# A change to a kernel

A Trainium2 kernel in raw Bass. Each change is traced through the code before it is run; then its result is given, and at the end why.

## The inputs

From the reference program:

~~~python
D_MODEL = 1024
BATCH = 1
SEQ = 1024
DEPTH = 1
DEC_BATCH = 8
DEC_SEQ = 16
PAST_LEN = 512
CHUNK = 64
N_META = 16
HEAD_DIM = 64
FOX_HEADS = 8
SWA_HEADS = 8
SWA_KV_HEADS = 2
WINDOW = 128
WINDOW_CHUNKS = WINDOW // CHUNK
SWA_BUF = min(WINDOW, PAST_LEN)
D_FF = 4 * D_MODEL
ROPE_THETA = 10000.0
Q_BLOCK = 128
EPS = 1e-6
FORGET_BIAS_INIT = 3.0
FOX_W = FOX_HEADS * HEAD_DIM
SWA_QW = SWA_HEADS * HEAD_DIM
SWA_KVW = SWA_KV_HEADS * HEAD_DIM
IN_SIZES = (FOX_W, FOX_W, FOX_W, FOX_HEADS, SWA_QW, SWA_KVW, SWA_KVW, D_MODEL, D_MODEL)
D_IN = sum(IN_SIZES)
kernel_name = "fox_swa_sink_meta_streaming_encoder_step"
_drawn_inputs = setup_inputs
def setup_inputs(seed: int = 0) -> dict:
    key = jax.random.key(seed)
    ks = jax.random.split(key, 20)
    nrm = lambda k, shape, scale: jax.random.normal(k, shape, jnp.float32) * scale
    return {
        'x_prompt': nrm(ks[0], (BATCH, SEQ, D_MODEL), 1.0),
        'x_sample': nrm(ks[1], (DEC_BATCH, DEC_SEQ, D_MODEL), 1.0),
        'cache_fox_k': nrm(ks[2], (DEPTH, DEC_BATCH, PAST_LEN, FOX_HEADS, HEAD_DIM), 1.0),
        'cache_fox_v': nrm(ks[3], (DEPTH, DEC_BATCH, PAST_LEN, FOX_HEADS, HEAD_DIM), 1.0),
        'cache_fox_logf': jax.nn.log_sigmoid(FORGET_BIAS_INIT + nrm(ks[4], (DEPTH, DEC_BATCH, PAST_LEN, FOX_HEADS), 1.0)),
        'cache_swa_k': nrm(ks[5], (DEPTH, DEC_BATCH, SWA_BUF, SWA_KV_HEADS, HEAD_DIM), 1.0),
        'cache_swa_v': nrm(ks[6], (DEPTH, DEC_BATCH, SWA_BUF, SWA_KV_HEADS, HEAD_DIM), 1.0),
        'meta_tokens': nrm(ks[7], (N_META, D_MODEL), 1.0),
        'w_in': nrm(ks[8], (DEPTH, D_MODEL, D_IN), D_MODEL ** -0.5),
        'b_forget': FORGET_BIAS_INIT + nrm(ks[9], (DEPTH, FOX_HEADS), 0.1),
        'attn_sinks': nrm(ks[10], (DEPTH, SWA_HEADS), 0.5),
        'w_o_fox': nrm(ks[11], (DEPTH, FOX_W, D_MODEL), FOX_W ** -0.5),
        'w_o_swa': nrm(ks[12], (DEPTH, SWA_QW, D_MODEL), SWA_QW ** -0.5),
        'w_out': nrm(ks[13], (DEPTH, D_MODEL, D_MODEL), D_MODEL ** -0.5),
        'g_pre_mix': 1.0 + nrm(ks[14], (DEPTH, D_MODEL), 0.05),
        'g_post_mix': 1.0 + nrm(ks[15], (DEPTH, D_MODEL), 0.05),
        'g_pre_mlp': 1.0 + nrm(ks[16], (DEPTH, D_MODEL), 0.05),
        'g_post_mlp': 1.0 + nrm(ks[17], (DEPTH, D_MODEL), 0.05),
        'w_up': nrm(ks[18], (DEPTH, D_MODEL, D_FF), D_MODEL ** -0.5),
        'w_down': nrm(ks[19], (DEPTH, D_FF, D_MODEL), D_FF ** -0.5),
    }
def setup_inputs(seed=0):
    import zlib
    import numpy as np
    out = dict(_drawn_inputs(seed))
    spreads = {}
    factors = {'attn_sinks': 8.0}
    for name, (base, spread) in spreads.items():
        noise = np.random.default_rng([zlib.crc32(name.encode()), seed]).standard_normal(out[name].shape)
        drawn = base * np.exp(spread * noise) if base else spread * noise
        out[name] = __import__('jax').numpy.asarray(drawn.astype(out[name].dtype))
    for name, factor in factors.items():
        out[name] = (out[name] * factor).astype(out[name].dtype)
    return out
~~~

## The kernel

This version passes the check below. Parts that the changes do not touch are left out, as marked.

~~~python
from contextlib import ExitStack
import concourse.bass as bass
from concourse import mybir
P = 128
F32 = mybir.dt.float32
F32R = mybir.dt.float32r
ALU = mybir.AluOpType
ACT = mybir.ActivationFunctionType
AX_X = mybir.AxisListType.X
D = 1024
KT = D // P
META, SEQ, STREAMS, NEW = 16, 1024, 8, 16
PAST, SBUF_WIN = 512, 128
SAMPLE = STREAMS * NEW
TOK = SEQ + SAMPLE
NT = META + TOK
KEYS = META + SEQ
S0 = KEYS
HEADS, DH = 8, 64
# ... lines 20 to 41 left out
ITEMS = 64
GROUPS = ITEMS // 2
STEPS = ITEMS + 3
KVB = [P * j for j in range(9)] + [KEYS]
def u_q(p):
    return 3 * p + 1
# ... lines 48 to 55 left out
def fox_w(i):
    return META + P * (i + 1)
# ... lines 58 to 80 left out
TURN, V_ROUND, K_ROUND, HI = {}, {}, {}, {}
# ... lines 82 to 102 left out
SWA_PRE, HI_PRE = number_rounds()
SWA_RB = SWA_PRE + 4
# ... lines 105 to 110 left out
        self.slot = b % 2
        self.nth = b // 2 + (per // 2) * it if per else b // 2
def layer(nc, I, O, scratch):
    o_scr, sig_scr, h_scr = scratch
    keep = ExitStack()
    with keep:
        def sb(name, shape, dt=F32, ctx=keep):
            return ctx.enter_context(nc.sbuf_tensor(name, shape, dt))
        def sem(name):
            return keep.enter_context(nc.semaphore(name))
        gb = [keep.enter_context(nc.psum_tensor(f"gb{c}", [P, 512], F32)) for c in range(3)]
        sc = [keep.enter_context(nc.psum_tensor(f"sc{c}", [P, 512], F32)) for c in range(2)]
        tp = [keep.enter_context(nc.psum_tensor(f"tp{c}", [P, 512], F32)) for c in range(2)]
        po = keep.enter_context(nc.psum_tensor("po", [P, 512], F32))
# ... lines 125 to 129 left out
        ident = sb("ident", [P, P])
# ... lines 131 to 136 left out
        mx, nm, ssum, rinv = small[:, 0:12], small[:, 12:16], small[:, 16:20], small[:, 20:24]
# ... lines 138 to 165 left out
        A2 = ExitStack()
        nA = [None, sb("nA1", [P, NT], ctx=A2)]
        kk = [sb(f"kk{s}", [P, KEYS], F32R, A2) for s in range(2)]
        qs = [sb(f"qs{s}", [P, 1024], F32R, A2) for s in range(2)]
        A0 = ExitStack()
        lz, le, lw_, ll, ld = (sb(f"lf{c}", [8, NT], ctx=A0) for c in range(5))
        lone, cum_lf = sb("lone", [8, KEYS], ctx=A0), sb("cum_lf", [8, KEYS], ctx=A0)
        A0.close()
# ... lines 174 to 180 stand in the diff
        nB = sb("nB", [P, NT], ctx=A2)
        nC = sb("nC", [P, NT], ctx=A2)
        oT = osT_rl[:, 0:SEQ]
        sh = u[0][:, 512:912]
        A2.close()
        A3 = ExitStack()
        kc, vc, kw, vw = ([None, None] for _ in range(4))
        qz = sb("qz", [P, 640], ctx=A3)
        qzs = sb("qzs", [P, P], ctx=A3)
        kc[1], vc[1] = sb("kc1", [P, 4 * 512], ctx=A3), sb("vc1", [P, 4 * 512], ctx=A3)
        kw[1], vw[1] = sb("kw1", [P, P], ctx=A3), sb("vw1", [P, P], ctx=A3)
        KcT = sb("KcT", [P, 4 * 512], ctx=A3)
        KwT = sb("KwT", [P, P], ctx=A3)
        kvn = sb("kvn", [P, 10 * NEW], ctx=A3)
        vn = sb("vn", [NEW, 5 * P], ctx=A3)
        Ps = sb("Ps", [P, 5 * P], ctx=A3)
        Pw = sb("Pw", [P, 272], ctx=A3)
        PTs = sb("PTs", [P, 8 * P], ctx=A3)
# ... lines 199 to 205 stand in the diff
        A3.close()
        A2k.close()
        A.close()
# ... lines 209 to 247 left out
        raw_full = [sem(f"raw_full{s}") for s in range(2)]
        w_hi, w_lo = sem("w_hi"), sem("w_lo")
        gemm_done = sem("gemm_done")
        bank_free = [sem(f"bank_free{c}") for c in range(3)]
        tp_full = sem("tp_full")
        tp_free = [sem(f"tp_free{s}") for s in range(2)]
        tp_hi = sem("tp_hi")
        sc_full, sc_free = sem("sc_full"), sem("sc_free")
        cst_in, cst_r, id_in, gpre_in = sem("cst_in"), sem("cst_r"), sem("id_in"), sem("gpre_in")
        x_in = [sem(f"x_in{t}") for t in range(10)]
        g_in, ssq_done, rstd_done, x_chain = sem("g_in"), sem("ssq_done"), sem("rstd_done"), sem("x_chain")
        sq_done, xs_done, x_hi, x_lo = sem("sq_done"), sem("xs_done"), sem("x_hi"), sem("x_lo")
        lf_chain, lf_act, lf_done, cum_out = sem("lf_chain"), sem("lf_act"), sem("lf_done"), sem("cum_out")
        ckb_in = [sem(f"ckb_in{h}") for h in range(2)]
        zero_s, one_set, tail_zero = sem("zero_s"), sem("one_set"), sem("tail_zero")
# ... lines 263 to 269 stand in the diff
        sig_done, sig_out = sem("sig_done"), sem("sig_out")
        rope_sh, rope_a, rope_b = sem("rope_sh"), sem("rope_a"), sem("rope_b")
        vb_kept, qb_kept, kb_out = sem("vb_kept"), sem("qb_kept"), sem("kb_out")
        c_in = [sem(f"c_in{e}") for e in range(2)]
        sam_free, s_stage, s_cs, s_red = sem("sam_free"), sem("s_stage"), sem("s_cs"), sem("s_red")
        s_exp, s_sum, s_scl = sem("s_exp"), sem("s_sum"), sem("s_scl")
        sg_in = [sem(f"sg_in{e}") for e in range(2)]
        o_hi, o_lo, m_sum, m_hi, m_lo = sem("o_hi"), sem("o_lo"), sem("m_sum"), sem("m_hi"), sem("m_lo")
        wo_hi, wo_lo = sem("wo_hi"), [sem(f"wo_lo{e}") for e in range(2)]
        g2_in, g3_in, rv_done = sem("g2_in"), sem("g3_in"), sem("rv_done")
        xr_in = [sem(f"xr_in{e}") for e in range(2)]
        dn_full, dn_free = sem("dn_full"), sem("dn_free")
        hT_full, hT_free, h_hi = sem("hT_full"), [sem(f"hT_free{e}") for e in range(2)], sem("h_hi")
        h_done, hn_done, sq_a, sq_b = sem("h_done"), sem("hn_done"), sem("sq_a"), sem("sq_b")
        h_out = [sem(f"h_out{e}") for e in range(2)]
        u_hi, u_sq, u_lo, d_hi, d_lo = sem("u_hi"), sem("u_sq"), sem("u_lo"), sem("d_hi"), sem("d_lo")
        yn_done, y_done, y_out = sem("yn_done"), [sem(f"y_done{e}") for e in range(2)], sem("y_out")
        def cols_of(w, c0, reg=None, step=0):
            v = w.rearrange("(k p) n -> p k n", p=P)
            cs_ = bass.ds(reg * step + c0, P) if step else slice(c0, c0 + P)
# ... lines 290 to 302 left out
        def hi(act, U, used=None):
# ... lines 304 to 306 left out
            nc.scalar.activation(wh[U.slot][:, :], raw[U.slot][:, :], ACT.Copy).then_inc(w_hi, 1)
        def lo(pool, U):
            pool.wait_ge(w_hi, U.n + 1)
            nc.gpsimd.tensor_tensor(wl[U.slot][:, :], raw[U.slot][:, :], wh[U.slot][:, :].bitcast(F32),
                                    ALU.subtract).then_inc(w_lo, 1)
        def gemm(pe, U, c, cols, between=()):
# ... lines 313 to 333 left out
        def four(bank):
            return bank[:, :].rearrange("p (j n) -> p j n", j=4)
        XROWS = [META] + [P] * 9
        XCOL = [0] + [META + P * t for t in range(9)]
        XSRC = [I["meta_tokens"]] + [I["x_prompt"][0, P * t:P * t + P, :] for t in range(8)] + [
            I["x_sample"].rearrange("b l d -> (b l) d")]
        def norm_sp(sp):
            sp.dma_start(ident[:, :], I["cst"][:, C_ID:C_ID + P]).then_inc(id_in, 16)
# ... lines 342 to 357 left out
        def norm_act(act):
# ... lines 359 to 372 left out
            for t in range(10):
                for later_ in between.get(t, ()):
                    square(later_)
                n, c0 = XROWS[t], XCOL[t]
                for h in range(2):
                    act.wait_ge(tp_full, 2 * t + h + 1)
                    nc.scalar.activation(Xh3[:, 4 * h:4 * h + 4, c0:c0 + n], four(tp[h])[:, :, 0:n],
                                         ACT.Copy).then_inc(x_hi, 1)
# ... lines 381 to 398 left out
        def norm_dve(v):
# ... lines 400 to 402 left out
            for t in range(11):
# ... lines 404 to 415 left out
                if t >= 1:
                    s, n, c0 = t - 1, XROWS[t - 1], XCOL[t - 1]
# ... lines 418 to 444 left out
        class Count:
            def __init__(self, b, per=0, it=0):
                self.slot = b % 2
                self.n = b + per * it if per else b
                self.half = b // 2 + (per // 2) * it if per else b // 2
        def later(base, d):
            return Count(base[0] + d, base[1], base[2])
        def positive(x):
            return not isinstance(x, int) or x > 0
        def round_fill(pe, R, blocks, n=P, m=P):
            if positive(R.half):
                pe.wait_ge(tp_free[R.slot], R.half)
            for j, src in enumerate(blocks):
                last = nc.tensor.transpose(four(tp[R.slot])[0:n, j, 0:m], src, ident[0:m, 0:m])
            last.then_inc(tp_full, 1)
# ... lines 460 to 470 left out
        def part(t, reg, size, c0=0):
# ... lines 472 to 553 left out
        def unit_kept(eng, m):
            for c in range(3):
                eng.wait_ge(bank_free[c], m + 1)
        def q_keep(act, m, c, p):
            a, b = CHUNK_ALL[c]
            if c == 0 and p >= 2:
                act.wait_ge(q_kept, p - 1)
                act.wait_ge(q_lo, 8 * (p - 1))
            gemm_wait(act, Unit(m), c)
            nc.scalar.activation(nA[p % 2][:, a:b], gb[c][:, 0:b - a], ACT.Copy, scale=-SCALE).then_inc(bank_free[c], 1)
        def k_keep(v, m, c, p):
            a, b = CHUNK_ALL[c]
            if c == 0 and p >= 1:
                v.wait_ge(k_kept, p)
                v.wait_ge(k_hi, 2 * p)
                v.wait_ge(tp_full, K_ROUND[p - 1][-1] + 1)
            gemm_wait(v, Unit(m), c)
            nc.vector.tensor_copy(nB[:, a:b], gb[c][:, 0:b - a]).then_inc(bank_free[c], 1)
        def v_keep(v, m, c, p):
            a, b = CHUNK_ALL[c]
            if c == 0 and p >= 1:
                v.wait_ge(v_kept, p)
                v.wait_ge(tp_full, V_ROUND[p - 1][-1] + 1)
            gemm_wait(v, Unit(m), c)
            nc.vector.tensor_copy(nC[:, a:b], gb[c][:, 0:b - a]).then_inc(bank_free[c], 1)
        def vb_keep(v, c):
            a, b = CHUNK_ALL[c]
            if c == 0:
                v.wait_ge(q_kept, 4)
                v.wait_ge(q_hi, 32)
            gemm_wait(v, Unit(U_VB), c)
            nc.vector.tensor_copy(nA[1][:, a:b], gb[c][:, 0:b - a]).then_inc(bank_free[c], 1)
        def gate_act(act, U, c, g):
# ... lines 587 to 589 left out
            nc.scalar.activation(sig[:, 384 * c:384 * c + 384], gb[c][:, 0:384], ACT.Tanh,
                                 scale=0.5).then_inc(bank_free[c], 1)
# ... lines 592 to 599 left out
        def rope_act(act, U, c, m, scale):
            a, b = CHUNK_ALL[c]
            gemm_wait(act, U, c)
            if positive(m):
                act.wait_ge(rope_b, m)
            for h in range(4):
                o = h ^ 1
                nc.scalar.activation(sh[32 * h:32 * h + 32, 0:b - a], gb[c][32 * o:32 * o + 32, 0:b - a],
                                     ACT.Copy, scale=scale).then_inc(rope_sh, 1)
        def rope_dve(v, U, c, m, scale, dst):
            a, b = CHUNK_ALL[c]
            v.wait_ge(rope_sh, m * 4 + 4)
            nc.vector.scalar_tensor_tensor(dst[:, a:b], gb[c][:, 0:b - a], scale, nB[:, a:b],
                                           ALU.mult, ALU.mult).then_inc(bank_free[c], 1)
        def rope_pool(pool, U, c, m, dst):
            a, b = CHUNK_ALL[c]
            pool.wait_ge(rope_sh, m * 4 + 4)
            nc.gpsimd.tensor_tensor(sh[:, 0:b - a], sh[:, 0:b - a], nC[:, a:b], ALU.mult).then_inc(rope_a, 1)
# ... lines 618 to 638 stand in the diff
                act.wait_ge(sc_full, FOX_CH[8 * H - 8])
            unit_kept(act, u_k(H // 2))
            nc.scalar.activation(kk[H % 2][hp, :], nB[hp, 0:KEYS], ACT.Copy).then_inc(k_hi, 1)
        def k_split_dve(v, H):
            hp = slice(DH * (H % 2), DH * (H % 2) + DH)
            lp = slice(DH - DH * (H % 2), P - DH * (H % 2))
            v.wait_ge(k_hi, H + 1)
            nc.vector.tensor_tensor(kk[H % 2][lp, :], nB[hp, 0:KEYS], kk[H % 2][hp, :].bitcast(F32),
                                    ALU.subtract).then_inc(k_lo, 1)
# ... lines 648 to 654 left out
        def fox_scores_pe(pe, n):
            H, i = fox_at(n)
            w, M = fox_w(i), n // 4
            if n % 4 == 0:
                pe.wait_ge(q_lo, 2 * M + 2)
# ... lines 660 to 671 left out
        def fox_max_dve(v, n):
            H, i = fox_at(n)
            us, ms, parts = u[n % 2], 3 * (n % 4), fox_chunks(i)
            if n >= 2:
                v.wait_ge(tp_full, TURN[n - 2][-1] + 1)
            if i == 0:
                v.wait_ge(ckb_in[H % 2], 16 * (H // 2) + 16)
            for j, (a, b) in enumerate(parts):
                C = Count(FOX_CH[n] + j)
# ... lines 681 to 684 left out
                nc.vector.tensor_tensor_reduce(us[:, a:b], sc[C.slot][:, 0:b - a], ckb[H % 2][:, a:b], 1.0, least,
                                               ALU.add, ALU.min, mx[:, ms + j:ms + j + 1]).then_inc(sc_free, 1)
        def fox_exp_act(act, n):
            us, m = u[n % 2][:, 0:fox_w(n % 8)], 3 * (n % 4) + len(fox_chunks(n % 8)) - 1
            act.wait_ge(sc_free, FOX_CH[n + 1])
            nc.scalar.activation(us, us, ACT.Exp, bias=mx[:, m:m + 1], scale=-1.0,
                                 accum_out=ssum[:, n % 4:n % 4 + 1]).then_inc(p_done, 1)
# ... lines 692 to 705 stand in the diff
                pool.wait_ge(tp_full, TURN[n - 2][-1] + 1)
# ... lines 707 to 716 stand in the diff
            if n == 0 and j == 0:
                act.wait_ge(cum_out, 16)
            if n % 2 == 0 and j == 0 and n >= 2:
                act.wait_ge(pv_done, n // 2)
            R = Count(TURN[n][j])
            act.wait_ge(tp_full, R.n + 1)
            nc.scalar.activation(PTh3[:, a:b, x:x + P], four(tp[R.slot])[:, 0:b - a, :], ACT.Copy).then_inc(tp_hi, 1)
        def fox_turned_dve(v, n, j):
            a, b = four_by_four(n % 8 + 2)[j]
            x = P * (n % 2)
            R = Count(TURN[n][j])
            v.wait_ge(tp_hi, HI[R.n])
            nc.vector.tensor_tensor(PTl3[:, a:b, x:x + P], four(tp[R.slot])[:, 0:b - a, :],
                                    PTh3[:, a:b, x:x + P].bitcast(F32), ALU.subtract).then_inc(tp_free[R.slot], 1)
        def fox_values_pe(pe, G):
            H, e = G // 4, G % 4
            rounds_read(pe, [Count(r) for n in (2 * G, 2 * G + 1) for r in TURN[n]])
            if G % 8 == 0:
                rounds_read(pe, [Count(r) for r in V_ROUND[G // 8]])
            if G >= 2:
                pe.wait_ge(o_done, G - 1)
            o = 2 * P * (G % 2)
# ... lines 739 to 744 left out
        def half_act(act, G, done):
            o = 2 * P * (G % 2)
            act.wait_ge(pv_done, G + 1)
            act.wait_ge(o_done, done)
            nc.scalar.activation(tmp[0:DH, :], po[DH:P, o:o + 2 * P], ACT.Copy).then_inc(o_half, 1)
        def fox_out_dve(v, G):
# ... lines 751 to 754 left out
            v.wait_ge(o_half, G + 1)
            nc.vector.tensor_tensor(oT[DH * (H % 2):DH * (H % 2) + DH, 2 * P * e:2 * P * e + 2 * P], po[0:DH, o:o + 2 * P],
                                    tmp[0:DH, :], ALU.add).then_inc(o_done, 1)
        def fox_store_o(sp, H):
            sp.wait_ge(o_done, 4 * H + 4)
# ... lines 760 to 768 left out
        def v_round_act(act, p, r):
# ... lines 770 to 773 left out
            act.wait_ge(tp_full, R.n + 1)
            nc.scalar.activation(Vs4[:, :, 4 * r:b, 0:DH], heads_of(tp[R.slot], 0, b - 4 * r), ACT.Copy).then_inc(tp_hi, 1)
            w = P * len(KVB[4 * r:4 * r + 4])
            nc.scalar.activation(tm[:, 512 * r:512 * r + w], tp[R.slot][:, 0:w], ACT.Copy).then_inc(tp_hi, 1)
        def v_round_dve(v, p, r):
            R, b = Count(V_ROUND[p][r]), min(4 * r + 4, 9)
            v.wait_ge(tp_hi, HI[R.n])
            nc.vector.tensor_tensor(Vs4[:, :, 4 * r:b, DH:P], heads_of(tp[R.slot], 0, b - 4 * r),
                                    Vs4[:, :, 4 * r:b, 0:DH].bitcast(F32), ALU.subtract).then_inc(tp_free[R.slot], 1)
        def k_round_act(act, p, r):
# ... lines 784 to 786 left out
            act.wait_ge(tp_full, R.n + 1)
            w = P * len(KVB[4 * r:4 * r + 4])
            nc.scalar.activation(tm[:, 512 * r:512 * r + w], tp[R.slot][:, 0:w], ACT.Copy).then_inc(tp_free[R.slot], 1)
        def kv_store(sp, p, rounds, p_out, s_out):
# ... lines 791 to 793 left out
            sp.dma_start(part(O[p_out][SEQ:KEYS, :], p, P), tm[0:META, SEQ:SEQ + P]).then_inc(kv_out, 16)
            sp.dma_start(part(O[s_out], p, P), tm[:, 9 * P:10 * P]).then_inc(kv_out, 16)
        def fox_pe(pe):
            for s in range(STEPS):
# ... lines 798 to 802 left out
                if 0 <= n < ITEMS:
                    for j in range(len(TURN[n])):
# ... lines 805 to 808 left out
                if s < ITEMS:
# ... lines 810 to 820 left out
                    k_round_pe(pe, p, t - 5)
                fill_pe(pe, FOX_FILL, FOX_FILL_UNITS, s, at_, fill)
        def fox_act(act):
# ... lines 824 to 829 stand in the diff
                    for j in range(len(TURN[n])):
                        fox_turned_act(act, n, j)
                if s < ITEMS:
                    fox_exp_act(act, s)
                if p < 4 and t in (2, 3):
                    for r in ((0, 1) if t == 2 else (2,)):
# ... lines 836 to 843 stand in the diff
                    if m in GATES:
                        gate_act(act, Unit(m), c, GATES.index(m))
                    elif m == U_KB:
                        rope_act(act, Unit(m), c, c, 1.0)
                    elif m in (u_q(1), u_q(2), u_q(3)):
# ... lines 849 to 851 left out
        def fox_dve(v):
            for s in range(STEPS):
                p, t = divmod(s, 16)
# ... lines 855 to 870 stand in the diff
                    fox_out_dve(v, s // 2 - 2)
                for m, c in FOX_ENDS[s]:
                    if m == U_KB:
# ... lines 874 to 877 left out
                    elif m in (u_v(1), u_v(2), u_v(3)):
                        v_keep(v, m, c, (m - 1) // 3)
                    elif m in (u_k(1), u_k(2), u_k(3)):
                        k_keep(v, m, c, (m - 1) // 3)
        def fox_keep_pool(pool, p, m, sem_, dst, src, sign):
            unit_kept(pool, m)
            nc.gpsimd.tensor_scalar(part(dst, p, P), src[:, S0:S0 + P], sign, None, ALU.mult).then_inc(sem_, 1)
        def fox_pool(pool):
            pool.wait_ge(lf_done, 1)
            for s in range(STEPS):
                p, t = divmod(s, 16)
                if s < ITEMS:
# ... lines 890 to 903 left out
        def fox_sp(sp):
            for s in range(STEPS):
# ... lines 906 to 919 left out
                if s == 58:
                    sp.wait_ge(tp_full, K_ROUND[3][-1] + 1)
# ... lines 922 to 928 left out
        def pre_round_pe(pe, j):
# ... lines 930 to 932 left out
            if j == 2:
                pe.wait_ge(rope_b, 3)
            if j < 3:
                src = [nA[1][:, c:c + P] for c in vb_blocks] + [kbT[:, S0 - P:S0], kbT[:, S0:S0 + P]]
                round_fill(pe, R, src[4 * j:4 * j + 4])
                return
            pe.wait_ge(tp_free[R.slot], R.half)
            for n, c0 in enumerate(KVB):
                last = nc.tensor.transpose(tp[R.slot][:, 8 * n:8 * n + 8], lfq[:, c0:c0 + P], ident[0:8, 0:8])
            last.then_inc(tp_full, 1)
# ... lines 943 to 947 left out
        def pre_act(act):
            act.wait_ge(rope_b, 3)
            for g in range(2):
                gp = slice(DH * g, DH * g + DH)
                nc.scalar.activation(kk[g][gp, :], kbT[gp, 0:KEYS], ACT.Copy).then_inc(k_hi, 1)
            hi(act, Unit(U_VB + 2))
            act.wait_ge(pv_done, GROUPS)
            for c in range(3):
                rope_act(act, Unit(U_QB0), c, 3 + c, -SCALE)
                if c < 2:
# ... lines 958 to 964 stand in the diff
            nc.scalar.activation(lfT[:, :], tp[R.slot][:, 0:80], ACT.Copy).then_inc(tp_free[R.slot], 1)
        def pre_round_act(act, j):
            R = Count(SWA_PRE + j)
            act.wait_ge(tp_full, R.n + 1)
            if j == 0:
                nc.scalar.activation(Vs4[0:META, :, 0:1, 0:DH], heads_of(tp[R.slot], 0, 1)[0:META], ACT.Copy).then_inc(tp_hi, 1)
            a, b = (1, 4) if j == 0 else (0, 4) if j == 1 else (0, 1)
            nc.scalar.activation(Vs4[:, :, 4 * j + a:4 * j + b, 0:DH], heads_of(tp[R.slot], a, b), ACT.Copy).then_inc(tp_hi, 1)
            nc.scalar.activation(vball[:, 512 * j:512 * j + 512], tp[R.slot][:, :], ACT.Copy).then_inc(tp_hi, 1)
        def pre_dve(v):
            for c in range(3):
                vb_keep(v, c)
            for g in range(2):
                gp, lp = slice(DH * g, DH * g + DH), slice(DH - DH * g, P - DH * g)
                v.wait_ge(k_hi, 8 + g + 1)
                nc.vector.tensor_tensor(kk[g][lp, :], kbT[gp, 0:KEYS], kk[g][gp, :].bitcast(F32),
                                        ALU.subtract).then_inc(k_lo, 1)
            for c in range(3):
                rope_dve(v, Unit(U_QB0), c, 3 + c, -SCALE, nA[0])
                if c < 2:
# ... lines 985 to 991 stand in the diff
            if j == 0:
                nc.vector.tensor_tensor(Vs4[0:META, :, 0:1, DH:P], heads_of(tp[R.slot], 0, 1)[0:META],
                                        Vs4[0:META, :, 0:1, 0:DH].bitcast(F32), ALU.subtract).then_inc(vs_done, 1)
            a, b = (1, 4) if j == 0 else (0, 4) if j == 1 else (0, 1)
            nc.vector.tensor_tensor(Vs4[:, :, 4 * j + a:4 * j + b, DH:P], heads_of(tp[R.slot], a, b),
                                    Vs4[:, :, 4 * j + a:4 * j + b, 0:DH].bitcast(F32), ALU.subtract).then_inc(tp_free[R.slot], 1)
        def pre_pool(pool):
            lo(pool, Unit(U_VB + 2))
            unit_kept(pool, U_VB)
            nc.gpsimd.tensor_copy(vbs[:, :], nA[1][:, S0:S0 + P]).then_inc(vb_kept, 1)
            for c in range(3):
                rope_pool(pool, Unit(U_QB0), c, 3 + c, nA[0])
            lo(pool, Unit(U_QB0 + 2))
        def pre_sp(sp):
            load(sp, Unit(U_VB + 4), parts_of(U_VB + 4))
            for j in range(4):
                round_read(sp, Count(SWA_PRE + j))
# ... lines 1009 to 1012 left out
            sp.dma_start(O["fox_f_p"][SEQ:KEYS, :], lfT[0:META, 64:72]).then_inc(kb_out, 16)
            sp.dma_start(O["fox_f_s"], lfT[:, 72:80]).then_inc(kb_out, 16)
# ... lines 1015 to 1046 stand in the diff
            for a, b, c in ((0, META + P, 0),) if i == 0 else ((0, META, 0), (META, META + 2 * P, s0)):
                nc.tensor.matmul(bank[:, a:b], qs[M % 2][:, qc:qc + P], kk[g][:, c:c + b - a], start=True, stop=False)
                last = nc.tensor.matmul(bank[:, a:b], qs[M % 2][:, 512 + qc:512 + qc + P], kk[g][:, c:c + b - a],
                                        start=False, stop=True)
            last.then_inc(sc_full, 1)
        def swa_max_dve(v, n):
            u_, i, h = swa_at(n)
            b, bias = (META + P, T_BAND0) if i == 0 else (META + 2 * P, T_BAND)
            C, ms = Count(SWA_CB + n), 3 * (n % 4)
            if n >= 2:
                v.wait_ge(tp_full, SWA_RB + n - 1)
            v.wait_ge(sc_full, C.n + 1)
            nc.vector.tensor_tensor_reduce(u[n % 2][:, 0:b], sc[C.slot][:, 0:b], cst[:, bias:bias + b], 1.0,
                                           nsink[:, 2 * u_ + h:2 * u_ + h + 1], ALU.add, ALU.min,
                                           mx[:, ms:ms + 1]).then_inc(sc_free, 1)
# ... lines 1062 to 1069 stand in the diff
            us, m = u[n % 2][:, 0:META + P + 1 if i == 0 else META + 2 * P + 1], 3 * (n % 4)
            act.wait_ge(sc_free, SWA_CB + n + 1)
            act.wait_ge(sink_set, n + 1)
            nc.scalar.activation(us, us, ACT.Exp, bias=mx[:, m:m + 1], scale=-1.0,
                                 accum_out=ssum[:, n % 4:n % 4 + 1]).then_inc(p_done, 1)
# ... lines 1075 to 1082 stand in the diff
        def swa_turned_act(act, n):
            a, b, x = swa_place(n)
            R = Count(SWA_RB + n)
            if n % 2 == 0 and n >= 4:
                act.wait_ge(pv_done, GROUPS + n // 2 - 1)
            act.wait_ge(tp_full, R.n + 1)
            nc.scalar.activation(PTh3[:, a:b, x:x + P], four(tp[R.slot])[:, 0:b - a, :], ACT.Copy).then_inc(tp_hi, 1)
        def swa_turned_dve(v, n):
            a, b, x = swa_place(n)
            R = Count(SWA_RB + n)
            v.wait_ge(tp_hi, HI_SWA + n + 1)
            nc.vector.tensor_tensor(PTl3[:, a:b, x:x + P], four(tp[R.slot])[:, 0:b - a, :],
                                    PTh3[:, a:b, x:x + P].bitcast(F32), ALU.subtract).then_inc(tp_free[R.slot], 1)
        def swa_values_pe(pe, G):
            u_, i = G // 8, G % 8
            rounds_read(pe, [Count(SWA_RB + 2 * G), Count(SWA_RB + 2 * G + 1)])
# ... lines 1099 to 1105 stand in the diff
                nc.tensor.matmul(po[:, o:o + 2 * P], vs, PTh3[0:k, b0 + t, :], start=(t == 0), stop=False)
                last = nc.tensor.matmul(po[:, o:o + 2 * P], vs, PTl3[0:k, b0 + t, :], start=False, stop=(t == (1 if i == 0 else 2)))
            last.then_inc(pv_done, 1)
        def swa_out_dve(v, G):
            u_, i = G // 8, G % 8
            o = 2 * P * (G % 2)
            if G == 0:
                v.wait_ge(o_out[0], 16 * 4)
                v.wait_ge(o_out[1], 16 * 4)
            elif i % 4 == 0:
                v.wait_ge(o_out[i // 4], 16 * (4 + u_))
            v.wait_ge(o_half, GROUPS + G + 1)
            for h in range(2):
                nc.vector.tensor_tensor(oT[DH * h:DH * h + DH, P * i:P * i + P], po[0:DH, o + P * h:o + P * h + P],
                                        tmp[0:DH, P * h:P * h + P], ALU.add).then_inc(o_done, 1)
        def swa_store_o(sp, u_, x):
            sp.wait_ge(o_done, GROUPS + 16 * u_ + 8 * x + 8)
            sp.dma_start(o_scr[FOX_W + P * u_:FOX_W + P * u_ + P, 512 * x:512 * x + 512],
# ... lines 1124 to 1146 stand in the diff
                    else:
                        u_ = (m - 17) // 2
# ... lines 1149 to 1166 stand in the diff
                        if c == 0 and u_ == 1:
                            v.wait_ge(vb_kept, 1)
# ... lines 1169 to 1174 stand in the diff
                g, r = (2 * u_ + h) // 4, (2 * u_ + h) % 4
                nc.vector.tensor_scalar(qbs[DH * g:DH * g + DH, P * r:P * r + P], nA[u_ % 2][DH * h:DH * h + DH, S0:S0 + P],
# ... lines 1177 to 1184 stand in the diff
                        rope_pool(pool, Unit(m), c, 3 + 3 * u_ + c, nA[u_ % 2])
                    if c == 2:
# ... lines 1187 to 1194 stand in the diff
                            gate_store(sp, Unit(m), GATES.index(m))
                        if m <= 24:
                            load(sp, Unit(m + 4), parts_of(m + 4))
                if s == 58:
                    sp.wait_ge(rope_b, 15)
                    sp.wait_ge(q_lo, 32 + 4 * 15 + 4)
                    sp.wait_ge(qb_kept, 8)
                    sam_caches(sp, Sam(0, 0))
            swa_store_o(sp, 3, 1)
# ... lines 1204 to 1243 left out
        def sam_pool(pool, it):
            for e in range(2):
# ... lines 1246 to 1255 left out
                for h in range(2):
                    hp = slice(DH * h, DH * h + DH)
# ... lines 1258 to 1261 left out
                    nc.gpsimd.tensor_copy(qz3[hp, :, NEW * h:NEW * h + NEW], b_cols(qTs[hp, :], 4, S.b)).then_inc(s_stage, 1)
                    nc.gpsimd.tensor_copy(qzs4[hp, :, h, :], b_cols(qbs[hp, :], 4, S.b)).then_inc(s_stage, 1)
# ... lines 1264 to 1271 left out
        def sam_rest_pe(pe, S, following):
                e, U = S.e, S.U
                def turn_f():
                    R = S.round(5)
                    pe.wait_ge(tp_free[R.slot], R.half)
                    for t in range(4):
                        last = nc.tensor.transpose(tp[R.slot][0:8, P * t:P * t + P], clf[:, 32 * e + 8 * t:32 * e + 8 * t + 8], ident[:, :])
                    last.then_inc(tp_full, 1)
                def turn_new(R, ks):
                    pe.wait_ge(s_stage, S.b * 8 + 8)
                    pe.wait_ge(tp_free[R.slot], R.half)
                    for t, k in enumerate(ks):
                        last = nc.tensor.transpose(tp[R.slot][0:NEW, P * t:P * t + P], kvn[:, NEW * k:NEW * k + NEW], ident[:, :])
                    last.then_inc(tp_full, 1)
# ... lines 1286 to 1348 left out
        def sam_rest_dve(v, S, following):
# ... lines 1350 to 1384 left out
            for h in range(2):
                hp = slice(DH * h, DH * h + DH)
# ... lines 1387 to 1417 left out
        def sg_load(sp, s, f, reg=None):
# ... lines 1419 to 1489 left out
        def mix_tile_dve(v, M, between=None):
# ... lines 1491 to 1631 left out
        def early(g, j, down):
# ... lines 1633 to 1703 left out
        def mlp_up_act(act, g, j, c):
# ... lines 1705 to 1710 left out
            us = slice(TOK * j + 384 * c, TOK * j + 384 * c + 384)
            nc.scalar.activation(Uh[:, us], rl[m % 2], ACT.Square).then_inc(u_hi, 1)
        def mlp_up_dve(v, g, j, c):
            m = 3 * j + c
            us = slice(TOK * j + 384 * c, TOK * j + 384 * c + 384)
# ... lines 1716 to 1720 left out
            nc.vector.tensor_tensor(Ul[:, us], rl2, Uh[:, us].bitcast(F32), ALU.subtract).then_inc(u_lo, 1)
        U_B = 2
        def mlp_down_pe(pe, g, t, h):
# ... lines 1724 to 1731 left out
            for j in range(GRP):
                us = slice(TOK * j + P * t, TOK * j + P * t + P)
# ... lines 1734 to 1770 left out
        def end_dve(v, t):
# ... lines 1772 to 1778 left out
            nc.vector.scalar_tensor_tensor(yt, yt, one(62), gend[:, :], ALU.mult, ALU.mult).then_inc(yn_done, 1)
# ... lines 1780 to 1831 left out
        def _(act):
            norm_act(act)
            hi(act, Unit(2))
            lf_act_(act)
# ... lines 1836 to 1842 stand in the diff
                    k_split_act(act, 0)
            fox_act(act)
            pre_act(act)
# ... lines 1846 to 1890 left out
        @block.vector
        def _(v):
            norm_dve(v)
# ... lines 1894 to 1900 stand in the diff
            for c in range(3):
                v_keep(v, 3, c, 0)
# ... lines 1903 to 2024 left out
def tables():
# ... lines 2026 to 2039 left out
    half = DH // 2
# ... lines 2041 to 2060 left out
    arrays, I = {}, {}
# ... lines 2062 to 2064 left out
        I[name] = nc.dram_tensor(f"in_{name}", a.shape, F32, kind="ExternalInput").ap()
    for name in ("w_in", "w_o_fox", "w_o_swa", "w_out", "w_up", "w_down"):
        I[name] = I[name].rearrange("o k n -> (o k) n")
# ... lines 2068 to 2077 left out
~~~

## The check

Each version is built for the chip and then run in the instruction-level simulator with its race detector on. The run must end, and the outputs must be finite and agree with the reference within bounds. A version can fail by a data race, a semaphore race, a deadlock, NaN or inf, wrong values, a read of memory that it has not written, or a refusal by the build. The simulator fills memory that was never written with NaN and refuses most reads of bytes that still belong to an earlier tile.

## Change 1, to the kernel above

~~~diff
--- before.py
+++ after.py
@@ -174,7 +174,6 @@
         Vs = sb("Vs", [P, 18 * P], F32R, A2)
         u = [sb(f"u{s}", [P, 9 * P], ctx=A2) for s in range(2)]
         tmp = sb("tmp", [P, 2 * P], ctx=A2)
-        dg = [sb(f"dg{s}", [P, P], ctx=A2) for s in range(2)]
         PTh = sb("PTh", [P, 18 * P], F32R, A2)
         PTl = sb("PTl", [P, 18 * P], F32R, A2)
         nA[0] = sb("nA0", [P, NT], ctx=A2)
@@ -199,7 +198,7 @@
         one8 = sb("one8", [8, 512], ctx=A3)
         lf16 = sb("lf16", [8, NEW], ctx=A3)
         cs = sb("cs", [8, 528], ctx=A3)
-        sb("before_first_caches", [P, 3328], ctx=A3)
+        sb("before_first_caches", [P, 3072], ctx=A3)
         clf = sb("clf", [P, 2 * 32], ctx=A3)
         kw[0], vw[0] = sb("kw0", [P, P], ctx=A3), sb("vw0", [P, P], ctx=A3)
         kc[0], vc[0] = sb("kc0", [P, 4 * 512], ctx=A3), sb("vc0", [P, 4 * 512], ctx=A3)
@@ -263,7 +262,7 @@
         q_kept, k_kept, v_kept = sem("q_kept"), sem("k_kept"), sem("v_kept")
         q_hi, q_lo, k_hi, k_lo, vs_done = sem("q_hi"), sem("q_lo"), sem("k_hi"), sem("k_lo"), sem("vs_done")
         kv_out, tab_in = sem("kv_out"), sem("tab_in")
-        p_done, sum_inv, dg_done = sem("p_done"), sem("sum_inv"), sem("dg_done")
+        p_done, sum_inv, p_scaled = sem("p_done"), sem("sum_inv"), sem("p_scaled")
         pv_done, o_half, o_done = sem("pv_done"), sem("o_half"), sem("o_done")
         o_out = [sem(f"o_out{x}") for x in range(2)]
         sink_set = sem("sink_set")
@@ -618,21 +617,22 @@
             pool.wait_ge(rope_a, m + 1)
             pool.wait_ge(bank_free[c], U.n + 1)
             nc.gpsimd.tensor_tensor(dst[:, a:b], dst[:, a:b], sh[:, 0:b - a], ALU.add).then_inc(rope_b, 1)
-        def q_split_act(act, M):
+        def q_split_act(act, M, y):
             p, h, c0 = M // 4, M % 4 // 2, META + 512 * (M % 2)
-            if M >= 2:
+            if M >= 2 and y == 0:
                 act.wait_ge(sc_full, FOX_CH[4 * M - 4])
-            unit_kept(act, u_q(p))
-            for x in (0, DH):
-                nc.scalar.activation(qs[M % 2][x:x + DH, 0:512], nA[p % 2][DH * h:DH * h + DH, c0:c0 + 512],
-                                     ACT.Copy).then_inc(q_hi, 1)
-        def q_split_dve(v, M):
+            if y == 0:
+                unit_kept(act, u_q(p))
+            x = DH * (h ^ y)
+            nc.scalar.activation(qs[M % 2][x:x + DH, 0:512], nA[p % 2][DH * h:DH * h + DH, c0:c0 + 512],
+                                 ACT.Copy).then_inc(q_hi, 1)
+        def q_split_dve(v, M, y):
             p, h, c0 = M // 4, M % 4 // 2, META + 512 * (M % 2)
             hp = slice(DH * h, DH * h + DH)
-            v.wait_ge(q_hi, 2 * M + 2)
-            for x in (0, DH):
-                nc.vector.tensor_tensor(qs[M % 2][x:x + DH, 512:1024], nA[p % 2][hp, c0:c0 + 512],
-                                        qs[M % 2][hp, 0:512].bitcast(F32), ALU.subtract).then_inc(q_lo, 1)
+            x = DH * (h ^ y)
+            v.wait_ge(q_hi, 2 * M + 1 + y)
+            nc.vector.tensor_tensor(qs[M % 2][x:x + DH, 512:1024], nA[p % 2][hp, c0:c0 + 512],
+                                    qs[M % 2][hp, 0:512].bitcast(F32), ALU.subtract).then_inc(q_lo, 1)
         def k_split_act(act, H):
             hp = slice(DH * (H % 2), DH * (H % 2) + DH)
             if H >= 2:
@@ -692,14 +692,10 @@
         def inv_dve(v, n):
             v.wait_ge(p_done, n + 1)
             nc.vector.reciprocal(rinv[:, n % 4:n % 4 + 1], ssum[:, n % 4:n % 4 + 1]).then_inc(sum_inv, 1)
-            v.wait_ge(sum_inv, n + 1)
-            nc.vector.tensor_scalar(dg[n % 2][:, :], ident[:, :], rinv[:, n % 4:n % 4 + 1], None, ALU.mult).then_inc(dg_done, 1)
-        def turn_pe(pe, R, n, cols):
-            if positive(R.half):
-                pe.wait_ge(tp_free[R.slot], R.half)
-            for j, c in enumerate(cols):
-                last = nc.tensor.matmul(four(tp[R.slot])[:, j, :], u[n % 2][:, c:c + P], dg[n % 2][:, :], start=True, stop=True)
-            last.then_inc(tp_full, 1)
+        def scale_act(act, n, w):
+            us = u[n % 2][:, 0:w]
+            act.wait_ge(sum_inv, n + 1)
+            nc.scalar.activation(us, us, ACT.Copy, scale=rinv[:, n % 4:n % 4 + 1]).then_inc(p_scaled, 1)
         def fox_tail_pool(pool, n):
             i = n % 8
             if n >= 2:
@@ -707,10 +703,10 @@
             nc.gpsimd.memset(u[n % 2][:, fox_w(i):P * (i + 2)], 0.0).then_inc(tail_zero, 1)
         def fox_turn_pe(pe, n, j):
             if j == 0:
-                pe.wait_ge(dg_done, n + 1)
+                pe.wait_ge(p_scaled, n + 1)
                 pe.wait_ge(tail_zero, n + 1)
             a, b = four_by_four(n % 8 + 2)[j]
-            turn_pe(pe, Count(TURN[n][j]), n, [P * m for m in range(a, b)])
+            round_fill(pe, Count(TURN[n][j]), [u[n % 2][:, P * m:P * m + P] for m in range(a, b)])
         def fox_turned_act(act, n, j):
             a, b = four_by_four(n % 8 + 2)[j]
             x = P * (n % 2)
@@ -824,6 +820,8 @@
             for s in range(STEPS):
                 p, t = divmod(s, 16)
                 n = s - 2
+                if 0 <= s - 1 < ITEMS:
+                    scale_act(act, s - 1, fox_w((s - 1) % 8))
                 if s >= 4 and s % 2 == 0:
                     half_act(act, s // 2 - 2, s // 2 - 2)
                 if 0 <= n < ITEMS:
@@ -836,8 +834,8 @@
                         v_round_act(act, p, r)
                 if p < 4 and t in (5, 6, 7):
                     k_round_act(act, p, t - 5)
-                if s % 4 == 1 and (s + 3) // 4 < 16:
-                    q_split_act(act, (s + 3) // 4)
+                if s % 4 in (1, 2) and (s + 3) // 4 < 16:
+                    q_split_act(act, (s + 3) // 4, s % 4 - 1)
                 if s % 8 == 4 and (s + 4) // 8 < 8:
                     k_split_act(act, (s + 4) // 8)
                 for m, c in FOX_ENDS[s]:
@@ -855,16 +853,19 @@
                 n = s - 2
                 if 0 <= s - 1 < ITEMS:
                     inv_dve(v, s - 1)
-                if 0 <= n < ITEMS:
-                    for j in range(len(TURN[n])):
-                        fox_turned_dve(v, n, j)
+                early = 1 if 0 <= n < ITEMS and len(TURN[n]) == 3 else 0
+                if early:
+                    fox_turned_dve(v, n, 0)
                 if s < ITEMS:
                     fox_max_dve(v, s)
+                if 0 <= n < ITEMS:
+                    for j in range(early, len(TURN[n])):
+                        fox_turned_dve(v, n, j)
                 if p < 4 and t in (2, 3):
                     for r in ((0, 1) if t == 2 else (2,)):
                         v_round_dve(v, p, r)
-                if s % 4 == 2 and (s + 2) // 4 < 16:
-                    q_split_dve(v, (s + 2) // 4)
+                if s % 4 in (2, 3) and (s + 2) // 4 < 16:
+                    q_split_dve(v, (s + 2) // 4, s % 4 - 2)
                 if s % 8 == 5 and (s + 3) // 8 < 8:
                     k_split_dve(v, (s + 3) // 8)
                 if s >= 4 and s % 2 == 0:
@@ -958,7 +959,8 @@
                     for j in ((0, 1), (2,))[c]:
                         pre_round_act(act, j)
                 if c == 1:
-                    qb_split_act(act, 0)
+                    for y in range(4):
+                        qb_split_act(act, 0, y)
             hi(act, Unit(U_QB0 + 2))
             R = Count(SWA_PRE + 3)
             act.wait_ge(tp_full, R.n + 1)
@@ -985,7 +987,8 @@
                     for j in ((0, 1), (2,))[c]:
                         pre_round_dve(v, j)
                 if c == 1:
-                    qb_split_dve(v, 0)
+                    for y in range(4):
+                        qb_split_dve(v, 0, y)
         def pre_round_dve(v, j):
             R = Count(SWA_PRE + j)
             v.wait_ge(tp_hi, HI_PRE + (3, 5, 7)[j])
@@ -1015,32 +1018,30 @@
             load(sp, Unit(U_QB0 + 4), parts_of(U_QB0 + 4))
         def swa_at(n):
             return n // 16, n % 16 // 2, n % 2
-        def qb_split_act(act, M):
-            u_, c0 = M // 4, META + 2 * P * (M % 4)
-            if M >= 2:
+        def qb_split_act(act, M, y):
+            u_, c0, h = M // 4, META + 2 * P * (M % 4), y // 2
+            if M >= 2 and y == 0:
                 act.wait_ge(sc_full, SWA_CB + 4 * M - 4)
-            act.wait_ge(rope_b, 3 + 3 * u_ + (0, 1, 1, 2)[M % 4] + 1)
-            for h in range(2):
-                for x in (0, DH):
-                    nc.scalar.activation(qs[M % 2][x:x + DH, 2 * P * h:2 * P * h + 2 * P],
-                                         nA[u_ % 2][DH * h:DH * h + DH, c0:c0 + 2 * P], ACT.Copy).then_inc(q_hi, 1)
-        def qb_split_dve(v, M):
-            u_, c0 = M // 4, META + 2 * P * (M % 4)
-            v.wait_ge(q_hi, 32 + 4 * M + 4)
-            for h in range(2):
-                hp = slice(DH * h, DH * h + DH)
-                for x in (0, DH):
-                    nc.vector.tensor_tensor(qs[M % 2][x:x + DH, 512 + 2 * P * h:512 + 2 * P * h + 2 * P],
-                                            nA[u_ % 2][hp, c0:c0 + 2 * P],
-                                            qs[M % 2][hp, 2 * P * h:2 * P * h + 2 * P].bitcast(F32),
-                                            ALU.subtract).then_inc(q_lo, 1)
+            if y == 0:
+                act.wait_ge(rope_b, 3 + 3 * u_ + (0, 1, 1, 2)[M % 4] + 1)
+            x = DH * (h ^ (y % 2))
+            nc.scalar.activation(qs[M % 2][x:x + DH, 2 * P * h:2 * P * h + 2 * P],
+                                 nA[u_ % 2][DH * h:DH * h + DH, c0:c0 + 2 * P], ACT.Copy).then_inc(q_hi, 1)
+        def qb_split_dve(v, M, y):
+            u_, c0, h = M // 4, META + 2 * P * (M % 4), y // 2
+            hp = slice(DH * h, DH * h + DH)
+            x = DH * (h ^ (y % 2))
+            v.wait_ge(q_hi, 32 + 4 * M + y + 1)
+            nc.vector.tensor_tensor(qs[M % 2][x:x + DH, 512 + 2 * P * h:512 + 2 * P * h + 2 * P],
+                                    nA[u_ % 2][hp, c0:c0 + 2 * P], qs[M % 2][hp, 2 * P * h:2 * P * h + 2 * P].bitcast(F32),
+                                    ALU.subtract).then_inc(q_lo, 1)
         def swa_scores_pe(pe, n):
             u_, i, h = swa_at(n)
             g, M = u_ // 2, n // 4
             if n == 0:
                 pe.wait_ge(k_lo, 10)
-            if n % 4 == 0:
-                pe.wait_ge(q_lo, 32 + 4 * M + 4)
+            if n % 4 < 2:
+                pe.wait_ge(q_lo, 32 + 4 * M + 2 + 2 * h)
             bank = chunk_slot(pe, Count(SWA_CB + n))
             qc = 2 * P * h + P * (i % 2)
             s0 = META + P * (i - 1)
@@ -1062,8 +1063,10 @@
         def swa_sink_pool(pool, n):
             u_, i, h = swa_at(n)
             b = META + P if i == 0 else META + 2 * P
-            if n >= 2:
+            if n >= 2 and i == 0:
                 pool.wait_ge(tp_full, SWA_RB + n - 1)
+            elif n >= 2:
+                pool.wait_ge(p_done, ITEMS + n - 1)
             nc.gpsimd.tensor_copy(u[n % 2][:, b:b + 1], nsink[:, 2 * u_ + h:2 * u_ + h + 1]).then_inc(sink_set, 1)
         def swa_exp_act(act, n):
             u_, i, h = swa_at(n)
@@ -1075,8 +1078,8 @@
         def swa_slices(i):
             return (0, META) if i == 0 else (0, META, META + P)
         def swa_turn_pe(pe, n):
-            pe.wait_ge(dg_done, ITEMS + n + 1)
-            turn_pe(pe, Count(SWA_RB + n), n, swa_slices(n % 16 // 2))
+            pe.wait_ge(p_scaled, ITEMS + n + 1)
+            round_fill(pe, Count(SWA_RB + n), [u[n % 2][:, c:c + P] for c in swa_slices(n % 16 // 2)])
         def swa_place(n):
             x, b = P * (n % 2), 3 * (n // 2 % 2)
             return b, b + len(swa_slices(n % 16 // 2)), x
@@ -1099,7 +1102,7 @@
             if G == 0:
                 pe.wait_ge(vs_done, 1)
                 rounds_read(pe, [Count(SWA_PRE + 1), Count(SWA_PRE + 2)])
-            pe.wait_ge(o_done, GROUPS + max(2 * G - 2, 0))
+            pe.wait_ge(o_done, GROUPS + 2 * G)
             o, b0 = 2 * P * (G % 2), 3 * (G % 2)
             for t, (k, blk) in enumerate(((META, 0), (P, 1)) if i == 0 else ((META, 0), (P, i), (P, i + 1))):
                 vs = Vs4[0:k, u_ // 2, blk, :]
@@ -1124,23 +1127,26 @@
                          oT[:, 512 * x:512 * x + 512]).then_inc(o_out[x], 16)
         def swa_pe(pe):
             for s in range(STEPS):
-                if s >= 4 and s % 2 == 0:
-                    swa_values_pe(pe, s // 2 - 2)
                 if 0 <= s - 2 < ITEMS:
                     swa_turn_pe(pe, s - 2)
                 if s < ITEMS:
                     swa_scores_pe(pe, s)
+                if s >= 5 and s % 2:
+                    swa_values_pe(pe, s // 2 - 2)
                 fill_pe(pe, SWA_FILL, SWA_FILL_UNITS, s, 0, SWA_FILL[s])
+            swa_values_pe(pe, GROUPS - 1)
         def swa_act(act):
             for s in range(STEPS):
-                if s >= 4 and s % 2 == 0:
-                    half_act(act, GROUPS + s // 2 - 2, GROUPS + 2 * (s // 2 - 2))
+                if 0 <= s - 1 < ITEMS:
+                    scale_act(act, ITEMS + s - 1, META + P if (s - 1) % 16 < 2 else META + 2 * P)
                 if 0 <= s - 2 < ITEMS:
                     swa_turned_act(act, s - 2)
+                if s >= 6 and s % 2 == 0:
+                    half_act(act, GROUPS + s // 2 - 3, GROUPS + 2 * (s // 2 - 3))
                 if s < ITEMS:
                     swa_exp_act(act, s)
-                if s % 4 == 1 and (s + 3) // 4 < 16:
-                    qb_split_act(act, (s + 3) // 4)
+                if s // 4 + 1 < 16:
+                    qb_split_act(act, s // 4 + 1, s % 4)
                 for m, c in SWA_ENDS[s]:
                     if m in GATES:
                         gate_act(act, Unit(m), c, GATES.index(m))
@@ -1149,18 +1155,19 @@
                         rope_act(act, Unit(m), c, 3 + 3 * u_ + c, -SCALE)
                     if c == 2:
                         hi(act, Unit(m + 2))
+            half_act(act, 2 * GROUPS - 1, GROUPS + 2 * (GROUPS - 1))
         def swa_dve(v):
             for s in range(STEPS):
                 if 0 <= s - 1 < ITEMS:
                     inv_dve(v, ITEMS + s - 1)
+                if s < ITEMS:
+                    swa_max_dve(v, s)
                 if 0 <= s - 2 < ITEMS:
                     swa_turned_dve(v, s - 2)
-                if s < ITEMS:
-                    swa_max_dve(v, s)
-                if s % 4 == 2 and (s + 2) // 4 < 16:
-                    qb_split_dve(v, (s + 2) // 4)
-                if s >= 4 and s % 2 == 0:
-                    swa_out_dve(v, s // 2 - 2)
+                if 1 <= s and (s - 1) // 4 + 1 < 16:
+                    qb_split_dve(v, (s - 1) // 4 + 1, (s - 1) % 4)
+                if s >= 6 and s % 2 == 0:
+                    swa_out_dve(v, s // 2 - 3)
                 for m, c in SWA_ENDS[s]:
                     if m not in GATES:
                         u_ = (m - 17) // 2
@@ -1169,6 +1176,7 @@
                         rope_dve(v, Unit(m), c, 3 + 3 * u_ + c, -SCALE, nA[u_ % 2])
                 if s % 16 == 10:
                     qbs_dve(v, s // 16)
+            swa_out_dve(v, GROUPS - 1)
         def qbs_dve(v, u_):
             v.wait_ge(rope_b, 3 + 3 * u_ + 3)
             for h in range(2):
@@ -1177,8 +1185,10 @@
                                         -1.0, None, ALU.mult).then_inc(qb_kept, 1)
         def swa_pool(pool):
             for s in range(STEPS):
-                if s < ITEMS:
-                    swa_sink_pool(pool, s)
+                if s == 0:
+                    swa_sink_pool(pool, 0)
+                if s + 1 < ITEMS:
+                    swa_sink_pool(pool, s + 1)
                 for m, c in SWA_ENDS[s]:
                     if m not in GATES:
                         u_ = (m - 17) // 2
@@ -1187,8 +1197,8 @@
                         lo(pool, Unit(m + 2))
         def swa_sp(sp):
             for s in range(STEPS):
-                if s >= 12 and s % 8 == 4:
-                    swa_store_o(sp, (s - 12) // 16, (s - 12) // 8 % 2)
+                if s >= 13 and s % 8 == 5:
+                    swa_store_o(sp, (s - 13) // 16, (s - 13) // 8 % 2)
                 for m, c in SWA_ENDS[s]:
                     if c == 2:
                         if m in GATES:
@@ -1836,7 +1846,8 @@
             for c in range(3):
                 q_keep(act, 1, c, 0)
             hi(act, Unit(3))
-            q_split_act(act, 0)
+            for y in range(2):
+                q_split_act(act, 0, y)
             for n in (4, 5):
                 hi(act, Unit(n))
                 if n == 4:
@@ -1894,7 +1905,8 @@
             for c in range(3):
                 lf_dve_z(v, c)
             lf_dve(v)
-            q_split_dve(v, 0)
+            for y in range(2):
+                q_split_dve(v, 0, y)
             for c in range(3):
                 k_keep(v, 2, c, 0)
             k_split_dve(v, 0)
~~~

### Trace

1. Hunks in order.
 - `dg` removed: PTh, PTl, nA0, nB, nC move down 256 floats. `before_first_caches` goes 3328 to 3072.
 - `dg_done` becomes `p_scaled`.
 - `q_split_*` take y, one half per call.
 - `inv_dve` loses the diagonal; `turn_pe` goes; `scale_act` scales u in place; turns use `round_fill` with `ident`.
 - Fox act/dve: `scale_act` added, split steps moved, `fox_max_dve` put before most `fox_turned_dve`.
 - `qb_split_*` take y; `swa_scores_pe` waits finer.
 - `swa_sink_pool` waits `p_done` for i>0 and runs a step earlier.
 - `swa_values_pe` waits `GROUPS + 2 * G` and moves to odd steps. half/out/store are later, with tails after the loops.
 - The preludes loop over y.

2. Layout. After qs, in floats: Vs 0..2304, u 2304..4608, tmp 4608..4864, PTh 4864..7168, PTl 7168..9472, nA0 from 9472. A0 starts at the same place: five lf of 1168 end at 5840, lone at 6880, cum_lf at 7920. Does nA0 now touch cum_lf? No, 9472 > 7920. PTh and PTl cover ld and cum_lf. PTh's first write follows `act.wait_ge(cum_out, 16)`, and PTl's follows that through `tp_hi`. For A3, clf, kw0, vw0, kc0 and vc0 drop 256 floats exactly as nA0 does, so the early `sam_caches` load at s==58 lands on the same tensors as before.

3. `scale_act`. Does it read an unfinished exp? `sum_inv` n+1 follows `p_done` n+1 in `inv_dve`, so the exp has completed. Is rinv slot n%4 overwritten early? inv(n+4) waits exp(n+4), which waits max(n+4), then turn(n+2), then scale(n+2), queued behind scale(n) on ScalarE, which the Trainium skill describes as strict FIFO. The per-partition scale is a [P,1] SBUF operand, a form ScalarE takes. Width is `fox_w` in fox, 144 or 272 in swa; the fox tail is zeroed separately and gated by `tail_zero`. Counts: 64 fox, then `ITEMS + n + 1`. In swa, slices start at 0, 16, 144, and end at 144 or 272, all scaled.

4. `round_fill`: fp32 u and fp32 ident into an fp32 bank, with the same tp_free wait and one tp_full. The result is u.T with rows already divided by the sum, the value the diagonal gave.

5. Fox DVE order. max(s) waits for the last turn of s-2. Could that turn need a release queued behind max(s)? i=7 has 9 blocks, 3 rounds, and its third needs the first's slot: `early` releases it. i=3..6 has two rounds on the two slots, whose earlier users were released by step s-1. i≤2 has one. v rounds stay after max on DVE and after exp on ACT. The PE lines around the v rounds are left out, but neither numbering nor PE order changes.

6. q split. ACT s=1,2 gives M=1, y=0,1; s=57,58 gives M=15. DVE s=2,3 gives M=1; PE needs q_lo 4 at s=4. For h=1, y=0 writes x=64, the half that `hp` reads, after q_hi 2M+1; y=1 writes x=0 after 2M+2. The reuse wait at y==0 stands ahead of y=1 on the same queue. `q_keep(2)` waits q_lo 8, reached at DVE step 11. FOX_ENDS is left out, but unit 7 follows units 4 to 6, and `q_split_act` needs unit 4 only by step 13.

7. qb split. ACT M=s//4+1, y=s%4: s=0..3 M=1, s=56..59 M=15. DVE runs one step later, 57..60. PE scores(4) needs q_lo 32+4+2, from DVE steps 1,2; scores(5) needs +4, from steps 3,4. Items with h=0 read columns 0:256 and 512:768, while y=2,3 write 256:512 and 768:1024, so the early scores overlap nothing. M=2 at s=4 waits `SWA_CB + 4`, scored already.

8. M=4 now waits rope_b 7 at ACT s=12 instead of 13. Has `rope_act` for unit 19 chunk 0 been issued by step 11? If not, ACT blocks on its own later instruction. Likewise M=8 needs unit 21 by 27 and M=12 unit 23 by 43. SWA_ENDS is left out; at a guessed steady pace of 11 units over 67 steps, unit 19 would start near step 6 and its first chunk would end near 8. Possible risk, no printed contradiction. In the other direction, unit 21 writing nA[0] must follow M=3's DVE split at step 12, previously 10; that pace puts it near 20.

9. Sink. n with i>0 writes column 272. Item n-2 either has i=0 (columns up to 144) or touched 272 only up to its exp; scale and turn stop at 271. `p_done ITEMS+n-1` is exp(n-2), which closes it. n=16 writes column 144, which turn(14) reads, and keeps the tp_full wait. sink(1) at step 0 follows `rope_pool` of QB0, behind `pv_done GROUPS`. Pool step 15 waits on turn(14) at PE step 16, whose scale is at the head of ACT step 15: no loop.

10. Values. PE s=5 gives G=0, s=65 G=30, then G=31. G waits o_done 32+2G, given by out(G-1) at DVE step 2G+4, before PE step 2G+5. half(G) and out(G) sit at step 2G+6, last in-loop G=30 at 66, tail 31. turned_act(n) at ACT n+2 waits pv_done 32+n/2-1, from values(n/2-2) at PE n+1. po is one bank: the stronger wait removes PE against DVE reads of the previous group there.

11. DVE swa: max(s) waits turn(s-2), which needs tp_free of round s-4, released at DVE step s-2. No loop. Store at s=13 waits o_done 40, out(3) at step 12; s=61 gives (3,0). The SP at s=58 now waits for DVE step 60; unit loads run four units ahead and out(28) at DVE 62 needs the s=53 store, so it clears.

12. Weighing. Counts, slots and the shifted overlay all agree. The riskiest new access is the in-place scale of u between exp and transpose, closed by `act.wait_ge(sum_inv, n + 1)` and `pe.wait_ge(p_scaled, n + 1)`. What remains open is the hidden SWA_ENDS timing, where a miss would most likely be a deadlock. The forecast is a pass.

Verdict before the run: it passes the check (chance of passing: 80 in 100).

### Result

The version passed the check. It also gave the right result on a Trainium2 chip.

## Why change 1 passed

A near version failed with a data race:

~~~text
PsumBankConflict: PSUM bank conflict (core 0): PE WRITE(po) and the earlier Activation READ(po) both use PSUM bank 7, partitions 64-95, and nothing orders them: the earlier instruction is Activation instruction #494 and engine PE is only synchronized with Activation instructions through #492.
Prior Instruction I-1907 : ACT Activation wait:S[o_done]>=32 out=[dt.float32@tmp_set:[[256, 64], [1, 256]]] in=[dt.float32@po_set+32768:[[512, 64], [1, 256]], 0, 1, 0] func=ActivationFunctionType.Copy  update:S[o_half]++1
[cut]
~~~

From that version to this one:

~~~diff
--- before.py
+++ after.py
@@ -1103,5 +1103,5 @@
                 pe.wait_ge(vs_done, 1)
                 rounds_read(pe, [Count(SWA_PRE + 1), Count(SWA_PRE + 2)])
-            pe.wait_ge(o_done, GROUPS + max(2 * G - 2, 0))
+            pe.wait_ge(o_done, GROUPS + 2 * G)
             o, b0 = 2 * P * (G % 2), 3 * (G % 2)
             for t, (k, blk) in enumerate(((META, 0), (P, 1)) if i == 0 else ((META, 0), (P, i), (P, i + 1))):
~~~

The easiest place to break was `po`, a single PSUM bank (bank 7) whose column halves alternate by `o = 2 * P * (G % 2)`. The PSUM page decides it: two engines on one bank and quadrant collide even at disjoint columns.

Before the change, `half_act` for G-1 stood at ACT step 2G+2, ahead of `swa_turned_act` for item 2G+1 at step 2G+3. The `rounds_read` in `swa_values_pe` therefore also covered that read of `po`. The change moves this `half_act` to ACT step 2G+4, behind `scale_act` and `swa_turned_act`, so that cover is lost.

`pe.wait_ge(o_done, GROUPS + 2 * G)` replaces it. `swa_out_dve` for G-1 brings `o_done` to 32+2G, and it first waits `o_half`, which that `half_act` raises.

The near version kept `max(2 * G - 2, 0)`, so G=1 waited only for 32. Its message shows the ACT read with `S[o_done]>=32` at partition 64, offset 0, which is the read of G=0; the PE write is likely that of G=1. ACT step 6 runs scale of item 5, turned of item 4, then half of 0. This fits #492 synchronised and #494 not: the PE turn waits on that scale only.

The trace in hindsight. The forecast was right. Step 10 decided it: it recounted that `swa_out_dve` of G-1 reaches 32+2G and noted that `po` is one bank. Step 10 is incomplete, though: it credits the stronger wait with "PE against DVE reads" and leaves out the ACT read in `half_act`, the one the near version raced on. Step 12 then ranks the in-place scale of `u` as riskiest rather than `po`.

Steps 5, 6, 8 and 11 rest partly on left-out lines. Step 8 also rests on a guessed pace of "11 units over 67 steps". The pass settles its open doubt: `SWA_ENDS` causes no deadlock with the earlier `rope_b` wait and no race on `nA[0]`.

To carry over. When a software-pipelined reader of a shared PSUM bank is moved later on its queue, recount whether the next writer's waits still cover that reader on every engine, treating different columns of one bank and quadrant as a conflict.
